# A change to a kernel

A Trainium2 kernel in Tile for eight cores. Each change is traced through the code before it is run; then its result is given, and at the end why.

## The inputs

From the reference program:

~~~python
D_MODEL = 2048
BATCH = 1
SEQ = 512
DEPTH = 1
HEAD_DIM = 128
MIX_W = D_MODEL
RET_HEADS = (MIX_W // 2) // HEAD_DIM
RET_W = RET_HEADS * HEAD_DIM
RET_CHUNK = 128
DSA_HEADS = (MIX_W // 2) // HEAD_DIM
DSA_KV_HEADS = 2
DSA_W = DSA_HEADS * HEAD_DIM
DSA_KV_W = DSA_KV_HEADS * HEAD_DIM
IDX_HEADS = 16
IDX_DIM = 64
TOPK_MAX = 256
Q_BLOCK = 128
D_FF = 4 * D_MODEL
N_MOD = 6
IN_SPLITS = (RET_W, RET_W, RET_W, RET_W,
             DSA_W, DSA_KV_W, DSA_KV_W,
             IDX_HEADS * IDX_DIM, IDX_DIM, IDX_HEADS)
IN_WIDTH = sum(IN_SPLITS)
EPS = 1e-6
kernel_name = "hybrid_retention_dsa_adaln_block"
_drawn_inputs = setup_float32
def setup_float32(seed: int = 0) -> dict:
    key = jax.random.key(0)
    ks = jax.random.split(key, 16)
    nrm = jax.random.normal
    f32 = jnp.float32
    return {
        "x": nrm(ks[0], (BATCH, SEQ, D_MODEL), f32),
        "c": nrm(ks[1], (BATCH, D_MODEL), f32),
        "w_ada": nrm(ks[2], (DEPTH, D_MODEL, N_MOD * D_MODEL), f32) * (0.5 * D_MODEL ** -0.5),
        "b_ada": nrm(ks[3], (DEPTH, N_MOD * D_MODEL), f32) * 0.01,
        "norm1_g": 1.0 + 0.02 * nrm(ks[4], (DEPTH, D_MODEL), f32),
        "norm2_g": 1.0 + 0.02 * nrm(ks[5], (DEPTH, D_MODEL), f32),
        "w_in": nrm(ks[6], (DEPTH, D_MODEL, IN_WIDTH), f32) * (D_MODEL ** -0.5),
        "ret_beta": 1.0 + 0.02 * nrm(ks[7], (DEPTH, RET_W), f32),
        "q_norm_g": 1.0 + 0.02 * nrm(ks[8], (DEPTH, HEAD_DIM), f32),
        "k_norm_g": 1.0 + 0.02 * nrm(ks[9], (DEPTH, HEAD_DIM), f32),
        "idx_k_norm_g": 1.0 + 0.02 * nrm(ks[10], (DEPTH, IDX_DIM), f32),
        "dsa_beta": 1.0 + 0.02 * nrm(ks[11], (DEPTH, DSA_W), f32),
        "w_out": nrm(ks[12], (DEPTH, MIX_W, D_MODEL), f32) * (MIX_W ** -0.5),
        "w_mlp1": nrm(ks[13], (DEPTH, D_MODEL, D_FF), f32) * (D_MODEL ** -0.5),
        "w_mlp2": nrm(ks[14], (DEPTH, D_FF, D_MODEL), f32) * (D_FF ** -0.5),
    }
def setup_float32(seed=0):
    import zlib
    import numpy as np
    out = dict(_drawn_inputs(seed))
    spreads = {}
    factors = {'b_ada': 3.281,
     'norm1_g': 8.0,
     'norm2_g': 21.226,
     'ret_beta': 36.558,
     'q_norm_g': 8.0,
     'k_norm_g': 8.0,
     'idx_k_norm_g': 8.0,
     'dsa_beta': 25.912}
    for name, (base, spread) in spreads.items():
        noise = np.random.default_rng([zlib.crc32(name.encode()), seed]).standard_normal(out[name].shape)
        drawn = base * np.exp(spread * noise) if base else spread * noise
        out[name] = __import__('jax').numpy.asarray(drawn.astype(out[name].dtype))
    for name, factor in factors.items():
        out[name] = (out[name] * factor).astype(out[name].dtype)
    return out
def setup_inputs():
    return {k: jnp.asarray(v).astype(jnp.bfloat16) for k, v in setup_float32(0).items()}
~~~

## The kernel

This version passes the check below. Parts that the changes do not touch are left out, as marked.

~~~python
import numpy as np
import ml_dtypes
from concourse import bass, mybir
BF = mybir.dt.bfloat16
F16 = mybir.dt.float16
F32 = mybir.dt.float32
OP = mybir.AluOpType
AF = mybir.ActivationFunctionType
AX = mybir.AxisListType
ENG = mybir.EngineType
EPS = 1e-6
NEG = -1e30
LOW = -3e38
A8 = ("core_a", "core_b", "hbm")
def input_shard_spec():
    return {
        "w_out": (None, None, A8),
        "w_mlp1": (None, None, A8),
        "w_mlp2": (None, None, A8),
    }
def _tables():
# ... lines 22 to 56 left out
    for r in range(8):
# ... lines 58 to 63 left out
        pc[r, :, 4] = al * EPS + 1 - al
# ... lines 65 to 74 left out
def kernel(tc, ins, outs):
# ... lines 76 to 85 left out
    with (
        tc.sbuf_pool(name="per", bufs=1) as per,
        tc.sbuf_pool(name="b1", bufs=1) as b1,
        tc.sbuf_pool(name="b2", bufs=1) as b2,
# ... lines 90 to 93 left out
    ):
        def T(shape, dt, name, pool_=per):
            return pool_.tile(shape, dt, name=name)
        def acc(name="acc"):
            return psa.tile([128, 512], F32, name=name, tag="acc")
# ... lines 99 to 102 left out
        def view(base, off, shape, dt):
            n = int(np.prod(shape[1:])) * (2 if dt == F32 else 1)
            ap = base[:, off : off + n]
            ap = ap if dt == BF else ap.bitcast(dt)
            if len(shape) == 3:
                ap = ap.rearrange("p (a b) -> p a b", a=shape[1])
            return ap
        arena = T([128, 32768], BF, "arena")
        U = [T([128, 4096], BF, f"U{h}") for h in range(2)]
        wout = T([128, 16, 256], BF, "wout")
        x = [arena[:, 2048 * q : 2048 * (q + 1)].rearrange("p (a d) -> p a d", a=4) for q in range(4)]
        xT = arena[:, 8192:16384].rearrange("p (k t) -> p k t", k=16)
        aoff = [(12288, 8192, 0, 4096), (16384, 20480, 24576, 28672)]
        aAG = [[arena[:, o : o + 4096].rearrange("p (r f) -> p r f", r=8) for o in aoff[h]] for h in range(2)]
        slotAG = [arena[:, 16384 + 2048 * h : 18432 + 2048 * h].rearrange("p (r f) -> p r f", r=8) for h in range(2)]
        slot16 = [slotAG[h].bitcast(F16) for h in range(2)]
        yrAG = [arena[:, 24576 + 2048 * h : 26624 + 2048 * h].rearrange("p (r f) -> p r f", r=8) for h in range(2)]
        ydAG = [arena[:, 28672 + 2048 * h : 30720 + 2048 * h].rearrange("p (r f) -> p r f", r=8) for h in range(2)]
# ... lines 121 to 124 left out
        sh2AG = T([128, 8, 2], F32, "sh2AG")
# ... lines 126 to 128 left out
        wi1t = [b1.tile([128, 3, 4, 128], BF, name=f"wi1_{q}", offset=3072 * q) for q in range(4)]
        wad = [b1.tile([128, 16, 256], BF, name=f"wad{i}", offset=12288 + 8192 * i) for i in range(2)]
        wi2 = [b2.tile([128, 16, 128], BF, name=f"wi2_{i}", offset=4096 * i) for i in range(4)]
        xg = b2.tile([128, 16, 512], BF, name="xg", offset=16384)
        order = tc.manual_schedule(engines={ENG.SP, ENG.PE, ENG.DVE, ENG.Activation, ENG.Pool})
        with order, tc.collective(
            replica_groups=[list(range(8))],
            shared_outs=[arena[:, 16384:], arena[:, 0:16384], U[0][:], U[1][:], sc1AG[:], sh1AG[:], sh2AG[:]]
            + [t[:] for t in a2aO + ssqAG + [a2aQ]],
            sems=32,
        ) as cc:
            nsem = [0]
            def AG(out, in_, pat="R p f -> S p R f"):
                s = cc.sems[nsem[0]]
                nsem[0] += 1
                inc = cc.remote_dma_broadcast_einops(out, in_, remote_sem=s, repeat=pat)
                cc.wait_inc(s, inc, acquire=[out])
# ... lines 146 to 150 left out
            def after(ins_, dep):
                tc.add_manual_dep(ins_.ins, dep.ins.name, mybir.DependencyInfo(mybir.DependencyClass.Sync, mybir.DependencyReason.DATA))
            sp = nc.sync.dma_start
# ... lines 154 to 165 left out
            nc.scalar.dma_start(out=cc_raw[:], in_=ins["c"][0].rearrange("(p k) -> p k", p=128))
            nc.scalar.dma_start(out=idt[:], in_=dbf[:, 0:128])
            nc.scalar.dma_start(out=rowsA[:], in_=ins["norm1_g"][0].rearrange("(k p) -> k p", p=128))
            act.preload_act_table_set("natural_log_exp_and_others")
            pid = nc.sync.partition_id()
            xin = ins["x"][0].rearrange("(a p) d -> p a d", p=128)
            wada = ins["w_ada"][0].rearrange("(p k) c -> p k c", k=16)
            win = ins["w_in"][0].rearrange("(k p) c -> p k c", p=128)
            soff = ((pid < 4) * (pid * 128 - 1488) + 6608)
            soff = soff.with_bounds(min_val=5120, max_val=6608)
            def load_ada(m, tile):
                return sp(out=tile[:], in_=wada[:, :, bass.ds(pid * 256 + m * 2048, 256)])
            def load_x(q):
                return sp(out=x[q], in_=xin[:, :, 512 * q : 512 * (q + 1)])
            def load_wi1(q):
                ks = slice(4 * q, 4 * q + 4)
                sp(out=wi1t[q][:, 0], in_=win[:, ks, bass.ds(pid * 128 + 5632, 128)])
                sp(out=wi1t[q][:, 1], in_=win[:, ks, bass.ds(soff, 128)])
                sp(out=wi1t[q][:, 2], in_=win[:, ks, bass.ds(pid * 128 + 4096, 128)])
            def load_wi2(i, kh):
                ks = slice(8 * kh, 8 * kh + 8)
                return sp(out=wi2[i][:, ks, :], in_=win[:, ks, bass.ds(pid * 128 + 1024 * i, 128)])
            load_ada(1, wad[0])
            sp(out=rowsB[:], in_=ins["b_ada"][0].rearrange("(m c) -> m c", m=6)[:, bass.ds(pid * 256, 256)])
            sp(out=pc[:], in_=dpc[bass.ds(pid, 1), :, :].rearrange("o p f -> p (o f)"))
# ... lines 191 to 208 left out
            pool.memset(epsc[:], EPS)
# ... lines 210 to 216 left out
            idA2 = T([128, 128], F32, "idA2")
# ... lines 218 to 220 left out
            def warmup(n):
                ps = mps("warm")
                for _ in range(n):
                    pe.matmul(ps[:], warm[:, 0:128], warm, start=True, stop=True)
            warmup(13)
# ... lines 226 to 229 left out
            dve.tensor_scalar(ce[:], ce[:], 1.0, None, op0=OP.add)
# ... lines 231 to 233 left out
            dve.tensor_tensor(cs[:], cc_raw[:], cr[:], op=OP.mult)
# ... lines 235 to 244 left out
            dve.tensor_scalar(idE[:], id32[:], EPS, None, op0=OP.mult)
            n1c = cols[:, 0:16]
            mods = T([128, 6, 2], F32, "mods")
            def ada(m, wt_):
                ps = mps("adaps")
                for j in range(2):
                    for k in range(16):
                        pe.matmul(ps[:, 2 * j : 2 * j + 2], wt_[:, k, 128 * j : 128 * (j + 1)], chl[:, k, :], start=k == 0, stop=k == 15)
                sb = rot.tile([128, 4], F32, name="adasb", tag="adasb")
                dve.tensor_copy(sb[:], ps[:, 0:4])
                for j in range(2):
                    r_ = dve.scalar_tensor_tensor(mods[:, m, j : j + 1], sb[:, 2 * j : 2 * j + 1], cols[:, 16 + 6 * j + m : 17 + 6 * j + m], sb[:, 2 * j + 1 : 2 * j + 2], op0=OP.add, op1=OP.add)
                return r_
            m1 = ada(1, wad[0])
            AG(sc1AG[:], mods[:, 1, :])
# ... lines 260 to 266 left out
            sp(out=rowsC[0:8, :], in_=ins["dsa_beta"][0].rearrange("(k p) -> k p", p=128))
            sp(out=rowsC[8:9, :], in_=ins["ret_beta"][0:1, bass.ds(pid * 128, 128)])
            sp(out=rowsC[9:10, :], in_=ins["q_norm_g"][0:1, :])
            sp(out=rowsC[10:11, :], in_=ins["k_norm_g"][0:1, :])
            sp(out=rowsC[11:12, 0:64], in_=ins["idx_k_norm_g"][0:1, :])
            sp(out=rowsC[11:12, 64:128], in_=ins["idx_k_norm_g"][0:1, :])
            sp(out=rowsC[12:14, :], in_=ins["norm2_g"][0, bass.ds(pid * 256, 256)].rearrange("(k p) -> k p", p=128))
            load_wi2(0, 0)
            load_wi2(0, 1)
            sp(out=ta[:], in_=dta[:, :])
            sp(out=t32[:], in_=d32[:, :])
            sp(out=tb[:], in_=dbf[:, 128:672])
            sp(out=cbt[:], in_=dcb[bass.ds(pid, 1), :, :].rearrange("o p f -> p (o f)"))
            gp = T([128, 16], F32, "gp")
            gpf = T([128, 16], F32, "gpf")
            psG, p_iq, p_sl, p_dq = acc("psG"), acc("p_iq"), acc("p_sl"), acc("p_dq")
            def xt(q):
                for kk in range(4):
# ... lines 285 to 290 left out
                    else:
                        act.copy(xT[:, k, :], ps[:])
            ssq = T([128, 4], F32, "ssq")
            x2d = arena[:, 0:4096].rearrange("p (q a d) -> p a q d", q=2, a=4)
            def squares(aa):
                for a in aa:
                    junk = view(arena, 20480, [128, 1024], BF).rearrange("p (q d) -> p q d", q=2)
                    act.activation(junk, x2d[:, a], AF.Square, accum_out=ssq[:, a : a + 1])
# ... lines 299 to 303 left out
            wlo = [view(U[1], 2048 * c, [128, 16, 128], F16) for c in range(2)]
            wd = b1.tile([128, 16, 128], F16, name="wd", offset=28672)
            whp = view(arena, 28672, [128, 32, 128], F16)
            def prep(q):
                for k in range(4 * q, 4 * q + 4):
# ... lines 309 to 311 left out
                    for c in (1, 0):
                        dve.scalar_tensor_tensor(wlo[c][:, k, :], w[:, c, k % 4, :], (gp, gpf)[c][:, k : k + 1], wh[:, c, :], op0=OP.mult, op1=OP.subtract)
# ... lines 314 to 316 left out
            def mm_hi(q):
                for k in range(4 * q, 4 * q + 4):
                    pe.matmul(p_iq[:], whp[:, 2 * k, :], xT[:, k, :], start=k == 0, stop=False)
            def mm_lo(q):
                for k in range(4 * q, 4 * q + 4):
                    pe.matmul(p_iq[:], wlo[0][:, k, :], xT[:, k, :], start=False, stop=False)
            def mk_wd(q):
                for k in range(4 * q, 4 * q + 4):
                    dve.tensor_scalar(wd[:, k, :], wi1t[k // 4][:, 2, k % 4, :], gp[:, k : k + 1], None, op0=OP.mult)
            def mm_dq(q):
                for k in range(4 * q, 4 * q + 4):
                    pe.matmul(p_dq[:], wd[:, k, :], xT[:, k, :], start=k == 0, stop=False)
            def make_xg(q):
                for k in range(4 * q, 4 * q + 4):
                    dve.tensor_scalar(xg[:, k, :], xT[:, k, :], gp[:, k : k + 1], None, op0=OP.mult)
            dg0 = view(arena, 4096, [128, 4, 128], F32)
            dg = T([128, 4, 128], F32, "dg")
            ms = T([128, 4], F32, "ms")
            rms_b, rms2 = (view(U[0], 1024 * i, [128, 512], F32) for i in range(2))
            xt(0)
            dve.scalar_tensor_tensor(gp[:], sc1AG[:].rearrange("p r j -> p (r j)"), 1.0, n1c, op0=OP.add, op1=OP.mult)
            dve.tensor_scalar(gpf[:], gp[:], ff, None, op0=OP.mult)
# ... lines 339 to 343 left out
            def biases(lo, blocks):
                n = len(blocks)
                ps = mps("biasps")
                for i, w in enumerate(blocks):
                    for k in range(16):
                        pe.matmul(ps[:, 2 * i : 2 * i + 2], w(k), sh1[:, k, :], start=k == 0, stop=k == 15)
                sb = rot.tile([128, 8], F32, name="biassb", tag="biassb")
                dve.tensor_copy(sb[:, 0 : 2 * n], ps[:, 0 : 2 * n])
                sv = sb[:, 0 : 2 * n].rearrange("p (i two) -> p i two", two=2)
                dve.tensor_tensor(bias[:, lo : lo + n], sv[:, :, 0], sv[:, :, 1], op=OP.add)
# ... lines 354 to 376 stand in the diff
            dve.tensor_copy(sh1[:, :, 0], sh1f)
            dve.tensor_tensor(sh1[:, :, 1], sh1f, sh1[:, :, 0], op=OP.subtract)
            rmsps = mps("rmsps")
# ... lines 380 to 393 stand in the diff
            def gen_qk():
                for i in range(2):
                    p_qk[i] = acc(f"p_qk{i}")
                    for k in range(16):
                        pe.matmul(p_qk[i][:], wi2[i][:, k, :], xg[:, k, :], start=k == 0, stop=False)
                        yield
            g_qk = gen_qk()
            def fill(g, n):
                for _ in range(n):
                    if next(g, "end") == "end":
                        return
            slot_in = [view(arena, 256 * h, [128, 256], F16) for h in range(2)]
            a2aI = [view(U[0], 2048 + 768 * h, [128, 8, 48], F32) for h in range(2)]
            a2aQI = view(U[0], 3584, [128, 8, 32], F32)
            def own(ap):
                return ap.rearrange("p (b s j) -> p b s j", b=2, s=8)
            def tmp(name, bufs=2):
                return rot.tile([128, 256], F32, name=name, tag=name, bufs=bufs)
            class H:
                pass
            P = [H(), H()]
            def half(h):
                return slice(256 * h, 256 * (h + 1))
            def slot1a(h):
# ... lines 418 to 428 stand in the diff
                act.activation(m2[:], ps[:, 0:256], AF.Ln)
                act.activation(m2[:], m2[:], AF.Exp, scale=-0.5)
                return m2
            def slot2(h):
                o = P[h]
                m2 = rs_of(pss_[h])
                sv = tmp("sv", 1)
                dve.scalar_tensor_tensor(sv[:], o.vs[:], sgn, m2[:], op0=OP.mult, op1=OP.mult)
                hi = rot.tile([128, 256], F16, name="hi", tag="hi", bufs=1)
                dve.tensor_copy(hi[:], sv[:])
                r_ = dve.scalar_tensor_tensor(slot_in[h], hi[:], f6, sv[:], op0=OP.mult, op1=OP.add)
                AG(slotAG[h], slot_in[h].bitcast(BF))
                return r_
            def add_bias(pp, c, i):
                dve.tensor_scalar(dg[:, i, :], id32[:], bias[:, c : c + 1], None, op0=OP.mult)
                pe.matmul(pp[:], dg[:, i, :], rms_b, start=False, stop=True)
            def add_bias16(pp, c, i):
                dve.tensor_scalar(dgb[:, i, :], idb, bias[:, c : c + 1], None, op0=OP.mult)
                pe.matmul(pp[:], dgb[:, i, :], rb16[:], start=False, stop=True)
            def dq1(h):
                o = P[h]
                sq = tmp("sq")
                act.activation(sq[:], p_dq[:, half(h)], AF.Square)
                o.psd = mps("msq_d")
                pe.matmul(o.psd[:, 0:256], idE[:], rms2[:, half(h)], start=True, stop=False)
                pe.matmul(o.psd[:, 0:256], onesD[:], sq[:], start=False, stop=True)
            def slot_copy(h):
                k16 = a2aI[h].bitcast(F16)
                act.copy(k16[:, :, 64:96].rearrange("p s (b j) -> p b s j", b=2), own(slot_in[h]))
            def iq_out(h):
                iv = a2aI[h][:, :, 0:32].rearrange("p s (b j) -> p b s j", b=2)
                r_ = act.copy(iv, own(p_iq[:, half(h)]))
                A2A(a2aO[h][:], a2aI[h])
                return r_
            def q_out(h):
                m2 = rs_of(P[h].psd)
                k16 = a2aQI.bitcast(F16)
                qv = k16[:, :, 32 * h : 32 * h + 32].rearrange("p s (b j) -> p b s j", b=2)
                for b in range(2):
                    ts = slice(256 * h + 128 * b, 256 * h + 128 * (b + 1))
# ... lines 469 to 486 stand in the diff
            mk_wd(1)
# ... lines 488 to 497 stand in the diff
            dve.tensor_copy(colC[:], colps[:, 0:14])
            dsab = colC[:, 0:8]
            retb, qg, kg, idxg = (colC[:, i : i + 1] for i in (8, 9, 10, 11))
            gqk = T([128, 1], F32, "gqk")
            dve.scalar_tensor_tensor(gqk[:], qg, 128 ** -0.5, kg, op0=OP.mult, op1=OP.mult)
            make_xg(2)
            make_xg(3)
            xo = T([128, 2, 512], BF, "xo")
            sp(out=xo[:], in_=xT[:, bass.ds(pid * 2, 2), :])
            bulk = []
            def throttled(d, n=2):
                if len(bulk) >= n:
                    after(d, bulk[-n])
                bulk.append(d)
            def load_ada2(m, t_):
                for kh in range(2):
                    throttled(sp(out=t_[:, 8 * kh : 8 * kh + 8, :], in_=wada[:, 8 * kh : 8 * kh + 8, bass.ds(pid * 256 + m * 2048, 256)]))
            for i in range(1, 4):
                for kh in range(2):
                    d_ = load_wi2(i, kh)
                    if i == 1 and kh == 0:
                        after(d_, last)
                    throttled(d_)
            throttled(sp(out=tcs[:], in_=dcs[:, :]))
            throttled(sp(out=D[:], in_=dpd[bass.ds(pid, 1), :, :].rearrange("o p f -> p (o f)")))
            wad2 = arena[:, 8192:12288].rearrange("p (k c) -> p k c", k=16)
            wsc2 = b1.tile([128, 16, 256], BF, name="wsc2", offset=16384)
            wsh2 = b1.tile([128, 16, 256], BF, name="wsh2", offset=24576)
            load_ada2(2, wad2)
            wo_in = ins["w_out"][0].rearrange("(k p) c -> p k c", p=128)
            for kh in range(2):
                throttled(sp(out=wout[:, 8 * kh : 8 * kh + 8, :], in_=wo_in[:, 8 * kh : 8 * kh + 8, :]))
            w1in = ins["w_mlp1"][0].rearrange("(k p) c -> p k c", p=128)
            w2in = ins["w_mlp2"][0].rearrange("(k p) c -> p k c", p=128)
            w1h = [None, None]
            load_ada2(4, wsc2)
            load_ada2(3, wsh2)
            def load_w1(i):
                w1h[i] = b1.tile([128, 16, 512], BF, name=f"w1_{i}", offset=16384 * i)
                for kh in range(4):
                    throttled(sp(out=w1h[i][:, 4 * kh : 4 * kh + 4, :], in_=w1in[:, 4 * kh : 4 * kh + 4, 512 * i : 512 * (i + 1)]))
            def w1(k, f):
                return w1h[f // 4][:, k, 128 * (f % 4) : 128 * (f % 4 + 1)]
            ik = view(U[1], 0, [128, 512], F32)
            vg = [view(U[1], 1024 + 512 * g, [128, 4, 128], F16) for g in range(2)]
            iqq = [view(U[1], 2048 + 512 * h, [128, 256], F32).rearrange("p (b r j) -> p b r j", b=2, r=8) for h in range(2)]
            qq = [view(U[1], 3072 + 256 * h, [128, 256], F16).rearrange("p (b r j) -> p b r j", b=2, r=8) for h in range(2)]
            orig = [view(arena, 20480 + 512 * h, [128, 256], F32) for h in range(2)]
            wk = [view(arena, 21504 + 512 * h, [128, 256], F32) for h in range(2)]
            L = [view(arena, 22528 + 256 * h, [128, 128], F32) for h in range(2)]
            Z = [view(arena, 23040 + 256 * h, [128, 128], F32) for h in range(2)]
            pool.memset(orig[1][:, 192:256], LOW)
            def ik1(h):
# ... lines 551 to 554 left out
                o.sq = tmp("sq")
                act.activation(o.sq[:], o.psk[:, 0:256], AF.Square)
            def ik2(h):
# ... lines 558 to 560 left out
                o.rs = tmp("m2")
                act.activation(o.rs[:], ps[:, 0:256], AF.Ln, bias=epsc[:])
                act.activation(o.rs[:], o.rs[:], AF.Exp, scale=-0.5)
            def ik3(h):
                dve.scalar_tensor_tensor(ik[:, half(h)], P[h].psk[:, 0:256], idxg, P[h].rs[:], op0=OP.mult, op1=OP.mult)
            def hw1(h):
                iv = a2aO[h][:, :, 0:32].rearrange("p r (b j) -> p b r j", b=2)
                act.copy(iqq[h], iv)
                a16 = a2aO[h][:].bitcast(F16)
                psw = scp("psw")
                for e in range(2):
                    for i, r in enumerate((4, 5, 6)):
                        pe.matmul(psw[:, 32 * e : 32 * e + 32], aselh[e], a16[:, r, 64:96], start=i == 0, stop=i == 2)
                P[h].psw = psw
            def qq_copy():
                a16 = a2aQ[:].bitcast(F16)
                for h in range(2):
                    act.copy(qq[h], a16[:, :, 32 * h : 32 * h + 32].rearrange("p r (b j) -> p b r j", b=2))
            def hw2(h):
                dve.tensor_tensor(S32[h][:, :, 0:16], P[h].psw[:, 0:64].rearrange("p (a j) -> p a j", a=4), mask16.unsqueeze(1).to_broadcast([128, 4, 16]), op=OP.mult)
            def scores(b, name):
                h, bb, nk = b // 2, b % 2, 128 * (b + 1)
                r_ = []
                for e in range(2):
# ... lines 585 to 591 stand in the diff
            def wsum(b, r_, pscore, g0):
                h, bb = b // 2, b % 2
                w = 64 * (b + 1)
                for hf in range(2):
                    po = pscore[32 * (g0 + hf) : 32 * (g0 + hf) + 32, 0:w]
                    for e in range(2):
                        pe.matmul(po, S32[h][:, 2 * e + bb, :], r_[e][:, w * hf : w * (hf + 1)], start=e == 0, stop=(e == 1 and hf == 0))
                    if hf == 1:
                        pe.matmul(po[:, w - 128 : w], sel16, cbt[:], start=False, stop=True)
            def gen_sort(h):
                G, W = ((64, 128), (128, 256))[h]
                for r in range(16):
                    src = orig[h] if r == 0 else wk[h]
# ... lines 605 to 614 left out
                dve.tensor_scalar(mb[h][0:G, 0:W], orig[h][0:G, 0:W], thr[0:G, :], NEG, op0=OP.is_lt, op1=OP.mult)
                yield
            ydin = [T([128, 8, 2, 16], BF, f"ydin{h}") for h in range(2)]
            def vtrans(h):
                for g in range(2):
# ... lines 620 to 622 left out
                    act.copy(vg[g][:, 2 * h : 2 * h + 2, :], ps[:, 0:256].rearrange("p (c d) -> p c d", c=2))
            def gen_dsa(b):
# ... lines 625 to 640 left out
                p = view(arena, 23552 + 512 * (b % 2), [128, 512], F16)
# ... lines 642 to 646 left out
                dve.tensor_scalar(p[:, 0:nk], p[:, 0:nk], rs[:], None, op0=OP.mult)
# ... lines 648 to 651 left out
                act.copy(pT[:, 0:nk], pst[:, 0:nk])
# ... lines 653 to 657 left out
                dve.tensor_tensor(ydin[h][:, :, bb, :], pso[:, 0:128].rearrange("p (h j) -> p h j", h=8), dsab.unsqueeze(2).to_broadcast([128, 8, 16]), op=OP.mult)
                yield
            rot_qk = [view(arena, 3072 + 512 * i, [128, 512], BF) for i in range(2)]
            rv16 = [view(arena, 1024 + 512 * i, [128, 512], BF) for i in range(2)]
            def rotate1(i):
                pp = p_qk[i]
                add_bias16(pp, 3 + i, 1 + i)
                act.copy(rv16[i], pp[:])
            swb = [view(arena, 6656 + 512 * i, [128, 512], BF) for i in range(2)]
            def rotate2(i):
                ps = mps("swp")
                pe.matmul(ps[:], swapm, rv16[i], start=True, stop=True)
                act.copy(swb[i], ps[:])
            def rotate3(i):
                dve.tensor_tensor(rv16[i], rv16[i], cos, op=OP.mult)
                dve.tensor_tensor(swb[i], swb[i], sin, op=OP.mult)
                dve.tensor_tensor(rot_qk[i], rv16[i], swb[i], op=OP.add)
            rv = view(arena, 4096, [128, 4, 128], F16)
            sg = view(arena, 4608, [128, 4, 128], F32)
            sge = view(arena, 5632, [128, 512], F32)
            rstdc = T([128, 4], F32, "rstdc")
            def bias_vg():
                for i in range(2):
                    dve.tensor_scalar(dgb[:, 3 + i, :], idb, bias[:, 5 + i : 6 + i], None, op0=OP.mult)
            pvg = [None] * 4
            def gen_vg():
                for a in range(4):
                    pvg[a] = acc(f"pvg{a}")
# ... lines 686 to 691 left out
            def vg_out(a):
                act.activation(rv[:, a, :], pvg[a][:, 0:128], AF.Copy, scale=rstdc[:, a : a + 1])
                act.activation(sg[:, a, :], pvg[a][:, 128:256], AF.Copy, scale=rstdc[:, a : a + 1])
            def gate(h):
                lo = 256 * h
                sgf = sg.rearrange("p a d -> p (a d)")[:, lo : lo + 256]
                e_ = sge[:, lo : lo + 256]
                dve.tensor_scalar(e_, sgf, -80.0, None, op0=OP.max)
                act.activation(e_, e_, AF.Exp, scale=-1.0)
                act.activation(e_, e_, AF.Ln, bias=1.0)
                act.activation(e_, e_, AF.Exp, scale=-1.0)
                dve.tensor_tensor(sgf, sgf, e_, op=OP.mult)
            sS = [view(arena, 6656 + (0, 512, 896, 1152)[i], [128, 512 - 128 * i], BF) for i in range(4)]
            def ret_scores(i):
                N = 512 - 128 * i
                ps = scp("psS")
                pe.matmul(ps[:, 0:N], rot_qk[1][:, 128 * i : 128 * (i + 1)], rot_qk[0][:, 128 * i : 512], start=True, stop=True)
                dve.scalar_tensor_tensor(sS[i], ps[:, 0:N], rstdc[:, i : i + 1], D[:, 0:N], op0=OP.mult, op1=OP.mult)
            yrin = [T([128, 256], BF, f"yrin{h}") for h in range(2)]
            def gen_ret(j):
# ... lines 712 to 722 left out
                act.activation(sgr[:], sg[:, j, :], AF.Copy, scale=lr[:])
                yield
                y = rot.tile([128, 128], BF, name="y", tag="y")
                dve.scalar_tensor_tensor(y[:], pso[:, 0:128], mv[:, 0:1], sgr[:], op0=OP.subtract, op1=OP.mult)
                pst = scp("pst_r", BF)
                pe.transpose(pst[:, 0:128], y[:], idb)
                act.activation(yrin[j // 2][:, 128 * (j % 2) : 128 * (j % 2 + 1)], pst[:, 0:128], AF.Copy, scale=retb)
                if j % 2 == 1:
                    AG(yrAG[j // 2], yrin[j // 2][:])
# ... lines 732 to 759 stand in the diff
            dve.tensor_reduce(ms[:], dg0, axis=AX.X, op=OP.add)
            dve.tensor_scalar(ms[:], ms[:], 1.0 / 2048, EPS, op0=OP.mult, op1=OP.add)
            dve.tensor_scalar(mse[:], ms[:], EPS, None, op0=OP.mult)
            act.activation(rstdc[:], ms[:], AF.Ln)
            act.activation(rstdc[:], rstdc[:], AF.Exp, scale=-0.5)
            fill(g_qk, 99)
            fill(g_sA, 5)
            biases(3, [lambda k, i=i: wi2[i][:, k, :] for i in range(2)])
            vtrans(0)
            qq_copy()
            fill(g_sA, 1)
# ... lines 771 to 774 left out
            biases(5, [lambda k, i=i: wi2[i][:, k, :] for i in (2, 3)])
# ... lines 776 to 778 left out
            g_vg = gen_vg()
            fill(g_vg, 4)
            fill(g_sA, 1)
            fill(d0, 1)
            fill(g_vg, 4)
            rotate3(0)
            fill(g_sA, 1)
            fill(d0, 1)
            fill(g_vg, 1)
# ... lines 788 to 858 stand in the diff
                sq = rot.tile([128, 2, 256], BF, name="sqx", tag="sq")
                for j in range(2):
                    dve.scalar_tensor_tensor(x1[:, j, hs], pm[h][:, 256 * j : 256 * (j + 1)], gate1[:, j : j + 1], xo[:, j, hs], op0=OP.mult, op1=OP.add)
                    act.activation(sq[:, j, :], x1[:, j, hs], AF.Square)
                    dve.tensor_scalar(u[:, j, :], x1[:, j, hs], g2s[:, j : j + 1], None, op0=OP.mult)
                AG(uAG[h], u[:].rearrange("p j t -> p (j t)"))
                ps = mps("ssqp")
                for t in range(2):
                    for j in range(2):
                        pe.matmul(ps[:, t : t + 1], sq[:, j, 128 * t : 128 * (t + 1)], onesb[:], start=j == 0, stop=j == 1)
                si = T([128, 2], F32, f"ssqi{h}")
                dve.tensor_copy(si[:], ps[:, 0:2])
                AG(ssqAG[h][:], si[:])
            def norm_x1(h):
                m = T([128, 2], F32, f"m{h}")
                dve.tensor_reduce(m[:], ssqAG[h][:].rearrange("p r t -> p t r"), axis=AX.X, op=OP.add)
                dve.tensor_scalar(m[:], m[:], 1.0 / 2048, EPS, op0=OP.mult, op1=OP.add)
# ... lines 876 to 880 left out
                for t in range(2):
                    dve.tensor_scalar(dg[:, 2 * h + t, :], id32[:], ln[:, t : t + 1], None, op0=OP.mult)
                    pe.matmul(ps[:, 128 * t : 128 * (t + 1)], ones32[:], dg[:, 2 * h + t, :], start=True, stop=True)
                act.copy(rms2b[h][:], ps[:, 0:256])
            x1t = T([128, 4, 256], BF, "x1t")
            def x1_tok(h):
                for t in range(2 * h, 2 * h + 2):
# ... lines 888 to 890 left out
                    act.copy(x1t[:, t, :], ps[:, 0:256])
            b2c = T([128, 8], F32, "b2c")
            def mlp1(h, f, ain):
                pz = acc("pz")
# ... lines 895 to 897 left out
                dve.scalar_tensor_tensor(zz[:], rms2b[h][:], b2c[:, f : f + 1], pz[:, 0:256], op0=OP.mult, op1=OP.add)
                dve.scalar_tensor_tensor(ain[:, f % 2, :], zz[:], 0.0, zz[:], op0=OP.max, op1=OP.mult)
            def mlp1_half(h, hook=None):
                for c in range(4):
# ... lines 902 to 906 left out
                    AG(aAG[h][c], ain[:].rearrange("p i t -> p (i t)"))
            g2b = T([128, 256], F32, "g2b")
            def gen_mlp2(h, t):
                py = acc("py")
                for c in range(4):
                    for r in range(8):
                        for i in range(2):
                            pe.matmul(py[:, 0:256], aAG[h][c][:, r, 256 * i + 128 * t : 256 * i + 128 * (t + 1)], w2(8 * r + 2 * c + i), start=(c, r, i) == (0, 0, 0), stop=(c, r, i) == (3, 7, 1))
                        if r % 4 == 3:
                            yield
                o1 = rot.tile([128, 256], F32, name="o1", tag="m2")
                dve.scalar_tensor_tensor(o1[:], py[:, 0:256], rstd2[h][:, t : t + 1], g2b[:], op0=OP.mult, op1=OP.mult)
                ob = rot.tile([128, 256], BF, name="ob", tag="ob")
                dve.tensor_tensor(ob[:], o1[:], x1t[:, 2 * h + t, :], op=OP.add)
# ... lines 921 to 942 stand in the diff
                dve.tensor_scalar(dg[:, i, :], id32[:], mods[:, 5, i : i + 1], None, op0=OP.mult)
                pe.matmul(psg[:, 128 * i : 128 * (i + 1)], ones32[:], dg[:, i, :], start=True, stop=True)
            act.copy(g2b[:], psg[:, 0:256])
            fill(g_sB, 1)
            norm_x1(0)
            def hook(f):
                fill(g_sB, 2)
                if f == 5:
                    wout_a(1)
            mlp1_half(0, hook)
            g20 = gen_mlp2(0, 0)
            fill(g_sB, 99)
            d2, d3 = gen_dsa(2), gen_dsa(3)
            fill(d2, 1)
            fill(d3, 1)
            fill(g20, 2)
            fill(d2, 1)
            fill(d3, 1)
            fill(g20, 2)
            fill(d2, 1)
            fill(d3, 1)
            AG(ydAG[1], ydin[1][:].rearrange("p h b j -> p (h b j)"))
            fill(g20, 99)
            wout_b(1)
            resid(1)
# ... lines 968 to 975 left out
~~~

## The check

Each version is built for the chip and then run in the instruction-level simulator with its race detector on. The run must end, and the outputs must be finite and agree with the reference within bounds. A version can fail by a data race, a semaphore race, a deadlock, NaN or inf, wrong values, a read of memory that it has not written, or a refusal by the build. The simulator fills memory that was never written with NaN and refuses most reads of bytes that still belong to an earlier tile. Tile gives a tile its slot at its first write; tiles of one tag take their slots in the order in which the code first writes them, while other ready work may be reordered; a deadlock over slots is found when the kernel is built. The race detector takes semaphore waits and drains, with what follows from them, as order. Queue order serves between TensorE's matmuls and transposes, except in the row-tile case below; on another engine it does not order a compute instruction's write after an earlier compute instruction's read, whatever the distance. It also counts as data races, when nothing orders them, two engines on one PSUM bank and 32-partition quadrant, reads included; two matmuls from different row tiles of one tiling mode into one bank and quadrant; and two Pool instructions in which different Q7 cores both read or both write the same 16 partitions, the cores being counted from each operand's start partition. A wait on an engine's compute instruction covers its earlier compute instructions. Most reads of SBUF or PSUM bytes last written under another tensor's name are refused, padding included.

## Change 1, to the kernel above

~~~diff
--- before.py
+++ after.py
@@ -354,23 +354,26 @@
             def w1col(c):
                 return lambda k: wi1t[k // 4][:, c, k % 4, :]
             prep(0)
+            warmup(8)
             xt(1)
+            warmup(2)
             mm_sl(0)
             prep(1)
             mm_hi(0)
-            squares((0, 1, 2, 3))
+            squares((0, 1))
             make_xg(0)
-            make_xg(1)
-            mm_lo(0)
             m0 = ada(0, wad[1])
             AG(sh1AG[:], mods[:, 0, :])
+            make_xg(1)
             mm_sl(1)
             xt(2)
-            mm_hi(1)
+            squares((2, 3))
+            mm_lo(0)
             gram(2)
             prep(2)
             act.activation(onesA[:], ones32[:], AF.Copy, scale=A1)
             act.activation(idA2[:], id32[:], AF.Copy, scale=A2)
+            mm_hi(1)
             xt(3)
             mm_sl(2)
             gram(3)
@@ -380,14 +383,15 @@
             for a in range(4):
                 dve.scalar_tensor_tensor(dg0[:, a, :], psG[:, 128 * a : 128 * (a + 1)], ssq[:, a : a + 1], id32[:], op0=OP.add, op1=OP.mult)
             prep(3)
-            mm_lo(1)
-            biases(1, [w1col(1)])
+            biases(0, [w1col(c) for c in range(3)])
             dve.tensor_tensor(bias[:, 1:2], bias[:, 1:2], f1, op=OP.mult)
             for h in range(2):
                 sl_ = slice(256 * h, 256 * (h + 1))
                 pe.matmul(rmsps[:, sl_], ones32[:], dg0[:, 2 * h : 2 * h + 2, :].rearrange("p a d -> p (a d)"), start=True, stop=True)
                 act.activation(rms_b[:, sl_], rmsps[:, sl_], AF.Ln, scale=1.0 / 2048, bias=epsc[:])
                 act.activation(rms_b[:, sl_], rms_b[:, sl_], AF.Exp, scale=0.5)
+                dve.tensor_scalar(rms2[:, sl_], rmsps[:, sl_], 1.0 / 2048, EPS, op0=OP.mult, op1=OP.add)
+            mm_lo(1)
             mm_sl(3)
             pss_ = [scp("msq_s0"), scp("msq_s1")]
             p_qk = [None, None]
@@ -418,11 +422,11 @@
                 o = P[h]
                 o.vs = tmp("vs")
                 dve.scalar_tensor_tensor(o.vs[:], rms_b[:, half(h)], bias[:, 1:2], p_sl[:, half(h)], op0=OP.mult, op1=OP.add)
-                dve.tensor_scalar(rms2[:, half(h)], rmsps[:, half(h)], 1.0 / 2048, EPS, op0=OP.mult, op1=OP.add)
                 o.sq = tmp("sq")
                 act.activation(o.sq[:], o.vs[:], AF.Square)
+            def slot1c(h):
+                pe.matmul(pss_[h][:, 0:256], idA2[:], rms2[:, half(h)], start=True, stop=False)
             def slot1b(h):
-                pe.matmul(pss_[h][:, 0:256], idA2[:], rms2[:, half(h)], start=True, stop=False)
                 pe.matmul(pss_[h][:, 0:256], onesA[:], P[h].sq[:], start=False, stop=True)
             def rs_of(ps):
                 m2 = tmp("m2")
@@ -469,18 +473,19 @@
                     r_ = dve.scalar_tensor_tensor(
                         qv[:, b], p_dq[:, ts].rearrange("p (s j) -> p s j", s=8), gqk[:], own(m2[:])[:, b], op0=OP.mult, op1=OP.mult)
                 return r_
-            mm_hi(2)
+            slot1c(0)
+            slot1c(1)
             slot1a(0)
             slot1a(1)
-            mm_lo(2)
+            mk_wd(0)
             slot1b(0)
             slot1b(1)
-            mk_wd(0)
+            mm_hi(2)
+            slot2(0)
+            mm_lo(2)
             mm_hi(3)
-            slot2(0)
+            slot2(1)
             mm_lo(3)
-            slot2(1)
-            biases(0, [w1col(0)])
             add_bias(p_iq, 0, 1)
             slot_copy(0)
             slot_copy(1)
@@ -488,10 +493,8 @@
             iq_out(0)
             last = iq_out(1)
             dve.tensor_copy(rb16[:], rms_b)
-            mm_dq(0)
             mk_wd(2)
             mk_wd(3)
-            mm_dq(1)
             colps = scp("colps2", BF)
             pe.transpose(colps[:, 0:14], rowsC[:], idb[0:14, 0:14])
             colC = T([128, 14], F32, "colC")
@@ -585,7 +588,7 @@
                     pr = slice(64 * e, 64 * e + 64)
                     psc = scp("psc")
                     pe.matmul(psc[:, 0:nk], iqq[h][pr, bb].rearrange("p r j -> p (r j)"), ik[pr, 0:nk], start=True, stop=True)
-                    r = view(arena, 12288 + 2048 * (b % 2) + 1024 * e, [128, 512], F32)
+                    r = tmp("vs") if b == 1 else view(arena, 12288 + 2048 * (b % 2) + 1024 * e, [128, 512], F32)
                     act.activation(r[:, 0:nk], psc[:, 0:nk], AF.Relu)
                     r_.append(r)
                 return r_
@@ -732,28 +735,30 @@
                 yield
             mse = T([128, 4], F32, "mse")
             ik1(0)
-            mm_dq(2)
+            mm_dq(0)
             ik2(0)
+            mm_dq(1)
+            ik3(0)
+            hw1(0)
+            hw2(0)
             ik1(1)
-            hw1(0)
-            ik3(0)
-            hw2(0)
-            mm_dq(3)
             psA = acc("pscoreA")
             r1 = scores(1, "a")
+            mm_dq(2)
             ik2(1)
-            biases(2, [w1col(2)])
             wsum(1, r1, psA, 0)
             act.copy(orig[0][0:64, 0:128], psA[0:64, 0:128])
             g_sA = gen_sort(0)
+            hw1(1)
+            mm_dq(3)
             add_bias16(p_dq, 2, 0)
             load_w1(0)
             dq1(0)
             dq1(1)
-            hw1(1)
+            fill(g_sA, 1)
             ik3(1)
             hw2(1)
-            fill(g_sA, 6)
+            fill(g_sA, 5)
             q_out(0)
             q_out(1)
             A2A(a2aQ[:], a2aQI)
@@ -788,71 +793,62 @@
             vg_out(0)
             fill(g_sA, 1)
             rotate3(1)
-            fill(g_vg, 4)
+            fill(g_vg, 9)
+            ada(2, wad2)
+            vg_out(1)
             fill(g_sA, 99)
             d1 = gen_dsa(1)
             fill(d1, 1)
             vtrans(1)
+            gate(0)
             ret_scores(0)
-            fill(g_vg, 3)
+            ada(4, wsc2)
             fill(d1, 1)
             ret_scores(1)
             fill(g_vg, 2)
-            vg_out(1)
             fill(d1, 1)
             AG(ydAG[0], ydin[0][:].rearrange("p h b j -> p (h b j)"))
             rr = [gen_ret(j) for j in range(4)]
-            gate(0)
             fill(rr[0], 1)
             fill(rr[1], 1)
+            wg2 = arena[:, 8192:12288].rearrange("p (k c) -> p k c", k=16)
+            load_ada2(5, wg2)
             fill(g_vg, 6)
             fill(rr[0], 1)
             fill(rr[1], 1)
-            ada(2, wad2)
-            wg2 = arena[:, 8192:12288].rearrange("p (k c) -> p k c", k=16)
-            load_ada2(5, wg2)
             r2 = scores(2, "b")
+            ada(3, wsh2)
+            AG(sh2AG[:], mods[:, 3, :])
             psB = acc("pscoreB")
-            ada(4, wsc2)
+            load_w1(1)
             wsum(2, r2, psB, 0)
             act.copy(orig[1][0:64, 0:192], psB[0:64, 0:192])
-            r3 = scores(3, "c")
-            ada(3, wsh2)
-            AG(sh2AG[:], mods[:, 3, :])
-            load_w1(1)
-            wsum(3, r3, psB, 2)
-            act.copy(orig[1][64:128, :], psB[64:128, 0:256])
             gate1 = mods[:, 2, :]
             g2s = T([128, 2], F32, "g2s")
             dve.scalar_tensor_tensor(g2s[:], mods[:, 4, :], 1.0, colC[:, 12:14], op0=OP.add, op1=OP.mult)
             g_sB = gen_sort(1)
-            fill(g_sB, 2)
-            fill(g_vg, 99)
-            vg_out(2)
-            vg_out(3)
-            for i in range(2, 4):
-                ret_scores(i)
             w2c = [None] * 4
-            for i in range(4):
-                w2c[i] = b2.tile([128, 16, 256], BF, name=f"w2_{i}", offset=8192 * i)
-                for kh in range(2):
-                    throttled(sp(out=w2c[i][:, 8 * kh : 8 * kh + 8, :], in_=w2in[:, 16 * i + 8 * kh : 16 * i + 8 * kh + 8, :]))
+            def load_w2():
+                for i in range(4):
+                    w2c[i] = b2.tile([128, 16, 256], BF, name=f"w2_{i}", offset=8192 * i)
+                    for kh in range(2):
+                        throttled(sp(out=w2c[i][:, 8 * kh : 8 * kh + 8, :], in_=w2in[:, 16 * i + 8 * kh : 16 * i + 8 * kh + 8, :]))
             def w2(k):
                 return w2c[k // 16][:, k % 16, :]
             x1 = T([128, 2, 512], BF, "x1")
             rstd2 = [T([128, 2], F32, f"rstd2{h}") for h in range(2)]
             rms2b = [T([128, 256], F32, f"rms2b{h}") for h in range(2)]
             pm = [None, None]
-            def wout_a(h):
-                pm[h] = acc("pm")
+            def wout_part(h, first, last_, rhs, k0):
+                if first:
+                    pm[h] = acc("pm")
                 for j in range(2):
                     for k in range(8):
-                        pe.matmul(pm[h][:, 256 * j : 256 * (j + 1)], wout[:, k, 128 * j : 128 * (j + 1)], yrAG[h][:, k, :], start=(j == 0 and k == 0), stop=False)
+                        pe.matmul(pm[h][:, 256 * j : 256 * (j + 1)], wout[:, k0 + k, 128 * j : 128 * (j + 1)], rhs[:, k], start=(first and j == 0 and k == 0), stop=(last_ and j == 1 and k == 7))
+            def wout_a(h):
+                wout_part(h, h == 1, h == 0, yrAG[h], 0)
             def wout_b(h):
-                yd = ydAG[h].rearrange("p c (h b j) -> p h b c j", h=8, b=2)
-                for j in range(2):
-                    for k in range(8):
-                        pe.matmul(pm[h][:, 256 * j : 256 * (j + 1)], wout[:, 8 + k, 128 * j : 128 * (j + 1)], yd[:, k], start=False, stop=(j == 1 and k == 7))
+                wout_part(h, h == 0, h == 1, ydAG[h].rearrange("p c (h b j) -> p h b c j", h=8, b=2), 8)
             def resid(h):
                 hs = half(h)
                 u = rot.tile([128, 2, 256], BF, name="u", tag="vs")
@@ -921,22 +917,33 @@
                 AG(outAG[h][t], ob[:])
                 r0 = 256 * h + 128 * t
                 nc.sync.dma_start(out=outs[0][0, r0 : r0 + 128, :].rearrange("p (r f) -> p r f", r=8), in_=outAG[h][t])
+            wout_b(0)
             wout_a(0)
+            resid(0)
+            r3 = scores(3, "c")
             ada(5, wg2)
-            wout_b(0)
-            resid(0)
-            gate(1)
-            fill(rr[2], 1)
-            fill(rr[3], 1)
-            fill(rr[2], 1)
-            fill(rr[3], 1)
             sh2 = T([128, 16], BF, "sh2")
             dve.tensor_copy(sh2[:], sh2AG[:].rearrange("p r j -> p (r j)"))
+            wsum(3, r3, psB, 2)
+            act.copy(orig[1][64:128, :], psB[64:128, 0:256])
             psb2 = mps("psb2")
             for f in range(8):
                 for k in range(16):
                     pe.matmul(psb2[:, f : f + 1], w1(k, f), sh2[:, k : k + 1], start=k == 0, stop=k == 15)
             dve.tensor_copy(b2c[:], psb2[:, 0:8])
+            fill(g_vg, 99)
+            vg_out(2)
+            vg_out(3)
+            load_w2()
+            fill(g_sB, 1)
+            for i in range(2, 4):
+                ret_scores(i)
+            gate(1)
+            fill(g_sB, 1)
+            fill(rr[2], 1)
+            fill(rr[3], 1)
+            fill(rr[2], 1)
+            fill(rr[3], 1)
             x1_tok(0)
             psg = mps("psg")
             for i in range(2):
~~~

### Trace

1. The hunks in order.
 - 354: adds `warmup(8)` and `warmup(2)` (an `mps` tile each); splits `squares`; moves `make_xg(1)`, `mm_lo(0)` and `mm_hi(1)` (`xg`, `p_iq`, `ssq`, arena junk at 20480).
 - 380: `biases(0, …)` over three blocks replaces three separate calls; `rms2` is computed beside `rms_b`; `mm_lo(1)` moves later.
 - 418: `slot1c` is split from `slot1b` (`pss_`).
 - 469: the slot chain, `mk_wd(0)`, `mm_hi` and `mm_lo` are reordered.
 - 488: `mm_dq(0)` and `mm_dq(1)` are removed here.
 - 585: `scores(1)` writes into `tmp("vs")` instead of the arena.
 - 732: all four `mm_dq` calls sit here; `hw1`, `ik3` and the sort fills move.
 - 788: `ada(2)`, `ada(4)`, `ada(3)`, the `wg2` load, `load_w1(1)` and `wout_part` are rearranged; `load_w2` becomes a function.
 - 921: `wout_b(0)` comes before `wout_a(0)`; `scores(3)`, `wsum(3)`, the rest of `g_vg`, `load_w2()` and the retention fills come later.

2. Hunk 354. `squares` reads `x2d`, arena 0:4096, which is `x[0]` and `x[1]`. Could something overwrite it before `squares((2, 3))`? `xt(2)` writes `xT` at 8192 and above. `dg0` is at 4096:5120 and is written later, after the `ssq` columns it reads. `slot_in` at 0:512 is first written in `slot2`, later still. For `p_iq`, `mm_hi(0)` with `start=k == 0` still precedes every `mm_lo`. Closed by `mm_hi(0)` standing above `mm_lo(0)`.

3. Hunk 380. `biases(0, [w1col(c) for c in range(3)])` has n=3 and fills `ps[:, 0:6]`; `sb` has 8 columns, and `bias[:, 0:3]` is written. `w1col(c)` is called inside the comprehension, so c is bound by argument. `sh1` is written just above. The scaling by `f1` then touches column 1 only, as before. Column 0 is read by `add_bias(p_iq, 0, 1)` and column 2 by `add_bias16(p_dq, 2, 0)`, both later. Closed.

4. `rms2` now reads `rmsps[:, sl_]` after the two ACT instructions, inside the same loop. Both engines read one bank; the dependency tracking orders a pair of engines on a bank. The bytes are U[0] columns 1024:2048. `rms_b` takes 0:1024 and `a2aI` begins at 2048, so there is no overlap. Closed.

5. Hunks 418 and 469. `slot1c(0)` and `slot1c(1)` open `pss_[0]` and `pss_[1]` with `start=True`; `slot1b` closes each with `start=False, stop=True`. Could another group clear their bits? Each is its own PSUM tile, and no other `scp` call appears between. `mm_hi(2)` writes `p_iq`. `slot2(h)` reads `pss_[h]` after `slot1b(h)`. In `p_iq`, `mm_hi(2)`, `mm_lo(2)`, `mm_hi(3)`, `mm_lo(3)` all precede `add_bias(p_iq, 0, 1)`, which stops the group. Closed.

6. Hunk 585. `tmp("vs")` is [128, 256] F32 and nk is 256 for b=1. `wsum` reads `r_[e][:, 128*hf : 128*(hf+1)]`, reaching column 256. The tag has two slots; the earlier users `P[0].vs` and `P[1].vs` are last read in `slot2`. `scores(1)` takes two and `wsum(1)` reads both. `u` in `resid` takes the tag later. Closed. The old target 14336:16384 was `xT` for k=12..15, which `mm_dq(3)` now reads after `scores(1)`, so this move protects those rows.

7. Are the other `xT` rows protected as well? `xT = arena[:, 8192:16384]` with k=16 puts row block k at 8192+512k. Hunk 732 places these reads:
 - `mm_dq(0)`: k=0..3, arena 8192:10240;
 - `mm_dq(1)`: k=4..7, 10240:12288;
 - `mm_dq(2)`: 12288:14336;
 - `mm_dq(3)`: 14336:16384.
 The unchanged lines between hunks 488 and 732 hold `wad2 = arena[:, 8192:12288].rearrange("p (k c) -> p k c", k=16)` and `load_ada2(2, wad2)`. Its loop for kh=0 writes `t_[:, 0:8, :]`, eight times 256 = 2048 columns, 8192:10240; for kh=1 it writes 10240:12288. Together these are exactly `xT` k=0..7.

8. Which comes first for these bytes? Before the change, `mm_dq(0)` and `mm_dq(1)` stood right after `iq_out(1)`, above the load, so the load waited for those reads. Now the text order is `load_ada2(2, wad2)`, then the function definitions, then `ik1(0)`, `mm_dq(0)`, `ik2(0)`, `mm_dq(1)`. The arena is one tile with a single allocation, and `wad2` is a slice of it, so no slot release holds the load back until the last reader. Dependencies follow the traced accesses: the DMA is the latest writer of 8192:12288, and the matmuls become readers of the DMA's data. They are ordered, so this is no race, and the bytes carry the name `arena`, are written and are finite.

9. Could `wd`, the other operand, save or stop it? `wd` is a `b1` tile at byte 28672, 4096 bytes long; `wsh2` covers 24576:32768. That is a pool tile, so `load_ada2(3, wsh2)` waits for `wd`'s release, after `mm_dq(3)`. Does this make a cycle? The SP queue waits there, but the `wad2` load is earlier on SP and does not wait on `wd`. What `mm_dq(3)` needs, namely `slotAG` and `a2aO`, comes from `AG` and `A2A` calls written before the load. `load_w1(0)` comes after `mm_dq(3)` in the text. No cycle follows from the printed lines.

10. Size of the error. `p_dq` sums 16 products `wd[k]·xT[k]`. For k=0..7, `xT` now holds `w_ada` values with standard deviation 0.5/√2048, about 0.011, where x has about 1. Half of the contraction is in effect lost. `dq1` and `q_out` normalise the result, so it stays finite but points elsewhere. With `q_norm_g` and `k_norm_g` scaled by 8 each, logits have a spread near 64, so the softmax is close to a selection and a changed q picks other keys. The result is multiplied by `dsab` (factor 25.912), goes through `ydin`, `AG` and `wout_b`, and enters the residual. This is far beyond rounding.

11. Hunk 788. `load_ada2(5, wg2)` writes 8192:12288 after `ada(2, wad2)` has read it. `load_w1(1)` lands on bytes 16384:32768 of `b1`, after `ada(4, wsc2)` and `ada(3, wsh2)`. `load_w2()` overwrites the bytes of `wi2` and `xg` only after `fill(g_vg, 99)`. `scores(2)` writes 12288:14336, after `mm_dq(2)`. These close.

12. Hunk 921. `wout_b(0)` has `first` true and `last_` false; `wout_a(0)` has the opposite, so `pm[0]` is started once and stopped once. For h=1, `wout_a(1)` starts and `wout_b(1)` stops. `wout_b` passes k0=8, matching the old `wout[:, 8 + k]`. `r3` uses 14336:16384, free by then. The yields of `gen_vg` are left out; with about 8 per a, `pvg[2]`, `pvg[3]`, `psB` and `pm[0]` would be live together, four tiles, and four `acc` tiles were already held at the start. No fault is shown here.

13. Weighing. The fault in steps 7 to 10 holds on every schedule, since the tracked order forces the `w_ada` load before the moved matmuls. Nothing printed faults earlier: the reads are ordered, written, in bounds and finite. The forecast is a run that ends with finite but wrong outputs, through the query projection of the sparse attention.

Verdict before the run: it gives wrong values (chance of passing: 3 in 100).

### Result

The version failed with a data race.

~~~text
concourse.bass_interp.WorkerRaceCondition: Worker process crashed during simulation: 1 (exit code 1), 2 (exit code 1), 3 (exit code 1), 4 (exit code 1), 5 (exit code 1), 6 (exit code 1), 7 (exit code 1), 8 (exit code 1)
Worker 1 raised bass_rust.RaceCondition: Multi-core race on arena_115: prior op issued by core 0, current op issued by core 7 (detected on core 0)
WRITE(arena_115) without proper synchronization with prior op READ(arena_115) which is core 0 PE instruction #1475, but this WRITE is only synchronized with core 0 PE instructions through #1405.
Prior Instruction I-1499 :  PE Matmult out=[dt.float32@pscoreB_1377_set+49152:[[512, 32], [1, 256]]] in=[dt.float32@arena_115_set+7936:[[16384, 128], [1, 256]], dt.float32@S32_1_177_set+96:[[128, 128], [1, 32]]] start_tensor_calc=False stop_tensor_calc=False tile_size=(128, 32) tile_position=(0, 96)  layer=timed_kernel
Current Instruction I-1805 :  PL RemoteDMABroadcastHostgenTriggerAnt wait:S[DVE_88]>=244 out=[dt.bfloat16@arena_115_set+12288:[[32768, 128], [1, 4096]]] in=[dt.bfloat16@ain_1756_set:[[512, 128], [1, 512]]] contiguous_bytes=1024 remote_sem=114 remote_sem_name=collective_13_88 local_sem_update=SyncUpdate(sync_type='semaphore', id=147, ant_name='DMAHOSTGEN2_88', update_mode='sem-add-imm', update_value=16, update_reg=None) src_stride_d=0 src_stride_i=262144 src_stride_j=0 dst_stride_s=1024 dst_stride_i=262144 dst_stride_j=0 dim_i=128 dim_j=1 dst_shared=False cce=0 cce_dtype=0 replica_group_size=8  [cut]
Prior Instruction Traceback:
File "kernel.py", line 927, in kernel
wsum(3, r3, psB, 2)
File "kernel.py", line 601, in wsum
pe.matmul(po, S32[h][:, 2 * e + bb, :], r_[e][:, w * hf : w * (hf + 1)], start=e == 0, stop=(e == 1 and hf == 0))
~~~

## Trying a fix

Core 7's write is `AG` of `aAG[0][0]`, arena 12288:16384. Core 0's read, PE #1475, is `wsum(3)`: 7936 float32 is column 15872, inside the `r` of `scores(3, "c")`. Synchronisation ends at #1405. With a load per bf16 matmul, two in `scores(3)`, 64 in `ada(5, wg2)` and four in `wsum(3)` make 70, so #1405 ends `resid(0)`, whose `ssqp` matmuls core 7 learns of through `ssqAG[0]`. Hunk 921 put `resid(0)` first. The same slip exposes `wg2` to `aAG[0][1]`, and the `rot_qk` reads of `ret_scores(2)` and `ret_scores(3)` to `aAG[0][2]`. The repair sends after all three; `gate(1)` and the last `rr` fills already followed it before the change. Separately, steps 7 and 8 hold: `load_ada2(2, wad2)` must follow `mm_dq(1)`.

~~~diff
--- before.py
+++ after.py
@@ -527,5 +527,4 @@
             wsc2 = b1.tile([128, 16, 256], BF, name="wsc2", offset=16384)
             wsh2 = b1.tile([128, 16, 256], BF, name="wsh2", offset=24576)
-            load_ada2(2, wad2)
             wo_in = ins["w_out"][0].rearrange("(k p) c -> p k c", p=128)
             for kh in range(2):
@@ -739,4 +738,5 @@
             ik2(0)
             mm_dq(1)
+            load_ada2(2, wad2)
             ik3(0)
             hw1(0)
@@ -920,5 +920,4 @@
             wout_b(0)
             wout_a(0)
-            resid(0)
             r3 = scores(3, "c")
             ada(5, wg2)
@@ -939,4 +938,5 @@
             for i in range(2, 4):
                 ret_scores(i)
+            resid(0)
             gate(1)
             fill(g_sB, 1)
~~~

The `ssqp` matmuls now follow every exposed read, so `ssqAG[0]` carries that order to each sender. The `wad2` load waits for `mm_dq(1)`, and SP may first wait at `wsh2` for `mm_dq(3)`, which needs neither load. `pm[0]` lives longer: with `pvg[2]`, `pvg[3]` and `psB` that is four `acc` tiles, as many as at the start. Order inside left-out generators is the remaining risk; a pass is likely. Chance of passing: 84 in 100.

The patched version passed the check.

The run confirms that the patched version passes the whole check; it was not run on a chip. The patch puts real order behind both pairs of accesses, but no run tested the `load_ada2` move or the `ret_scores` placement alone. That `aAG[0][2]` was exposed rests on left-out lines 902 to 906. It gives up sending `resid(0)` ahead of `scores(3)`. Another place, which was not run, is `resid` itself: send `uAG` early and hold back the `ssqp` matmuls.

## Why change 1 failed

The message names the missing order: a remote write must be synchronized with the receiver's earlier reads. In this kernel a peer learns of them only through a send or signal of this core that is ordered after them, received directly or by way of another core. In the earlier passing kernel the scores, `wsum` and `ada(5, wg2)` all stood above `resid(0)`, so its sends covered them. `yrAG[1]` leaves later, but its reader `wout_a(1)` waits for f == 5, too late for the first two `aAG[0]` sends.

On a chip, as far as the print shows, only the checker objects: no semaphore orders the pair, but core 7 must first do the same scores, retention and MLP work, and no overwritten read is shown.

The trace in hindsight. Step 12 went wrong: "`r3` uses 14336:16384, free by then". It checked earlier local users only and never asked which peer writes those columns next. The printed `aoff = [(12288, 8192, 0, 4096), …]`, the place of `AG(ssqAG[h][:], si[:])` inside `resid` and `if f == 5:` show the missing order. Step 11 closed `wg2` the same way and missed `ada(5, wg2)` against `aAG[0][1]`. Step 12's "No fault is shown here" and step 13's "Nothing printed faults earlier" are therefore false, and so is step 13's forecast of a run that ends.

The finding of steps 7 to 10 stands by text order. The wrong values it predicts were never seen in a run: the race stopped the failing version before any comparison, and the patched version moves the load below `mm_dq(1)` together with the cure of the race.

To carry over. When a change moves a read of a buffer that peers later overwrite, or moves a send that covered such a read, find the sends or signals from this core that each peer's write must wait for, directly or through another core. Check that at least one of them is still ordered after the read.
